# A change to a kernel

A Trainium2 kernel in raw Bass. Each change is traced through the code before it is run; then its result is given, and at the end why.

## The inputs

From the reference program:

~~~python
D_MODEL = 1024
BATCH = 1
SEQ = 512
DEPTH = 1
DEC_BATCH = 1
DEC_SEQ = 32
PAST_LEN = 256
CHUNK = 64
N_META = 16
D_CONV = D_MODEL
CONV_K = 31
N_HEADS = 16
HEAD_DIM = D_MODEL // N_HEADS
D_ATTN = N_HEADS * HEAD_DIM
D_FF = 4 * D_MODEL
Q_BLOCK = 128
EPS = 1e-6
ATTN_SCALE = HEAD_DIM ** -0.5
OFF_Q = 2 * D_CONV
OFF_K = OFF_Q + D_ATTN
OFF_V = OFF_K + D_ATTN
OFF_G = OFF_V + D_ATTN
D_IN = OFF_G + 2 * D_MODEL
kernel_name = "stickbreak_conformer_hybrid_step"
_drawn_inputs = setup_inputs
def setup_inputs(seed: int = 0) -> dict:
    key = jax.random.key(seed)
    ks = jax.random.split(key, 20)
    nrm = jax.random.normal
    f32 = jnp.float32
    return {
        "x_prompt": nrm(ks[0], (BATCH, SEQ, D_MODEL), f32),
        "x_sample": nrm(ks[1], (DEC_BATCH, DEC_SEQ, D_MODEL), f32),
        "cache_k": nrm(ks[2], (DEPTH, DEC_BATCH, PAST_LEN, N_HEADS, HEAD_DIM), f32),
        "cache_v": nrm(ks[3], (DEPTH, DEC_BATCH, PAST_LEN, N_HEADS, HEAD_DIM), f32),
        "cache_conv": 0.5 * nrm(ks[4], (DEPTH, DEC_BATCH, CONV_K - 1, D_CONV), f32),
        "meta": nrm(ks[5], (N_META, D_MODEL), f32),
        "g_mix": 1.0 + 0.1 * nrm(ks[6], (DEPTH, D_MODEL), f32),
        "w_in": nrm(ks[7], (DEPTH, D_MODEL, D_IN), f32) * D_MODEL ** -0.5,
        "w_dw": nrm(ks[8], (DEPTH, CONV_K, D_CONV), f32) * CONV_K ** -0.5,
        "b_dw": 0.02 * nrm(ks[9], (DEPTH, D_CONV), f32),
        "g_ln_conv": 1.0 + 0.1 * nrm(ks[10], (DEPTH, D_CONV), f32),
        "b_ln_conv": 0.02 * nrm(ks[11], (DEPTH, D_CONV), f32),
        "w_pw2": nrm(ks[12], (DEPTH, D_CONV, D_MODEL), f32) * D_CONV ** -0.5,
        "w_out": nrm(ks[13], (DEPTH, D_MODEL, D_MODEL), f32) * D_MODEL ** -0.5,
        "g_mlp": 1.0 + 0.1 * nrm(ks[14], (DEPTH, D_MODEL), f32),
        "w_up": nrm(ks[15], (DEPTH, D_MODEL, D_FF), f32) * D_MODEL ** -0.5,
        "w_down": nrm(ks[16], (DEPTH, D_FF, D_MODEL), f32) * D_FF ** -0.5,
        "g_final": 1.0 + 0.1 * nrm(ks[17], (D_MODEL,), f32),
    }
def setup_inputs(seed=0):
    import zlib
    import numpy as np
    out = dict(_drawn_inputs(seed))
    spreads = {}
    factors = {'b_dw': 4.637, 'b_ln_conv': 8.0}
    for name, (base, spread) in spreads.items():
        noise = np.random.default_rng([zlib.crc32(name.encode()), seed]).standard_normal(out[name].shape)
        drawn = base * np.exp(spread * noise) if base else spread * noise
        out[name] = __import__('jax').numpy.asarray(drawn.astype(out[name].dtype))
    for name, factor in factors.items():
        out[name] = (out[name] * factor).astype(out[name].dtype)
    return out
~~~

## The kernel

This version passes the check below. Parts that the changes do not touch are left out, as marked.

~~~python
from contextlib import ExitStack
import concourse.bass as bass
from concourse import mybir
P = 128
ACT = mybir.ActivationFunctionType
ALU = mybir.AluOpType
F32 = mybir.dt.float32
F32R = mybir.dt.float32r
BF16 = mybir.dt.bfloat16
D = 1024
KC = D // P
HEADS, HD = 16, 64
# ... lines 13 to 21 left out
KEYS = 5 * P
# ... lines 23 to 29 left out
T_Q, T_K, T_KC, T_V, T_VT, T_A, T_B, T_G = range(8)
# ... lines 31 to 44 left out
BACK = ((2 * P, P), (3 * P, P), (0, P), (P, P), (SEQ, DEC))
LAST_GROUP = N_GROUPS - 1
def build(nc, x_prompt, x_sample, cache_k, cache_v, cache_conv, meta, g_mix, w_in, w_dw, b_dw,
# ... lines 48 to 65 left out
    with ExitStack() as ctx:
        def sb(name, shape, dt=F32, where=ctx):
            return where.enter_context(nc.sbuf_tensor(name, shape, dt))
        def sem(name):
            return ctx.enter_context(nc.semaphore(name))
# ... lines 71 to 100 left out
        LOWER, UPPER = slice(0, P // 2), slice(P // 2, P)
# ... lines 102 to 104 left out
        sums, sums_both = ring_end(w_raw)[LOWER], ring_end(w_hi)
# ... lines 106 to 117 left out
        vT = sb("vT", [P, KEYS], where=loop)
# ... lines 119 to 148 left out
        q_twice = sb("q_twice", [P, 2, OUTTOK], F32R, where=loop)
        loop.close()
        post = ExitStack()
        gate_c = sb("gate_c", [P, KC, OUTTOK], where=post)
        part = sb("part", [P, 2, OUTTOK], where=post)
        rows_back = ExitStack()
        y_tok = sb("y_tok", [P, 5, D], where=rows_back)
        rows_back.close()
        s_hi = sb("s_hi", [P, KC, OUTTOK], F32R, where=post)
        s_lo = sb("s_lo", [P, KC, OUTTOK], F32R, where=post)
        post.close()
        mid.close()
        dense = ctx.enter_context(nc.psum_tensor("dense", [P, 2, 2, 512], F32))
        z = ctx.enter_context(nc.psum_tensor("z", [P, 4, 512], F32))
        pv = z[:, 3]
        rstd_x = z[:, 2:4].rearrange("p a c -> p (a c)")[:, 0:TOK]
        x_loaded = [sem(f"x_loaded{t}") for t in range(X_TILES)]
        rows_loaded = sem("rows_loaded")
        raw_loop = [sem(f"raw_loop{n}") for n in range(LOOP_UNITS)]
        raw_post = [sem(f"raw_post{n}") for n in range(4)]
        ck_loaded, cv_loaded = sem("ck_loaded"), sem("cv_loaded")
        hi_done = sem("hi_done")
        lo_done = [sem(f"lo_done{n}") for n in range(RING)]
        lo_first = [sem(f"lo_first{n}") for n in range(RING_LOOP)]
        lo_post = sem("lo_post")
        tile_done = sem("tile_done")
        emptied = [sem("emptied0"), sem("emptied1")]
        consts, mats = sem("consts"), sem("mats")
        rows_turned, rows_kept = sem("rows_turned"), sem("rows_kept")
        sq_done, root_done, diag_done, spread = (sem(n) for n in ("sq_done", "root_done", "diag_done", "spread"))
        fold_step, fold_done = sem("fold_step"), sem("fold_done")
        sums_step, sums_done, sumshi_done = sem("sums_step"), sem("sums_done"), sem("sumshi_done")
        eps_set, mean_kept = sem("eps_set"), sem("mean_kept")
        ln_step, rstd_done = sem("ln_step"), sem("rstd_done")
        n32_done, nhi_done, r_ready = sem("n32_done"), sem("nhi_done"), sem("r_ready")
        cur_done = sem("cur_done")
        qhi_done, khi_done = sem("qhi_done"), sem("khi_done")
        q_doubled = sem("q_doubled")
        a_kept, gb_abs, gb_exp, gb_ln, gb_log, gb_done = (sem(n) for n in ("a_kept", "gb_abs", "gb_exp", "gb_ln", "gb_log", "gb_done"))
        ga_abs, ga_exp, ga_ln, ga_log, ga_done = (sem(n) for n in ("ga_abs", "ga_exp", "ga_ln", "ga_log", "ga_done"))
        glu_done, tap_done, y_done = sem("glu_done"), sem("tap_done"), sem("y_done")
        q_kept, ckT_kept, k_kept, v_kept = sem("q_kept"), sem("ckT_kept"), sem("k_kept"), sem("v_kept")
# ... lines 191 to 196 stand in the diff
        sumy_done, mean_done, centred, ysq_done, ssum_done = (sem(n) for n in ("sumy_done", "mean_done", "centred", "ysq_done", "ssum_done"))
        var_done, u_done, silu_done, s_ready = (sem(n) for n in ("var_done", "u_done", "silu_done", "s_ready"))
        m_done, mhi_done, m_ready = (sem(n) for n in ("m_done", "mhi_done", "m_ready"))
        x2sq_done, x2sum_done, ss2_done = (sem(n) for n in ("x2sq_done", "x2sum_done", "ss2_done"))
        h2_ready, u32_done, uhi_done, u_ready = (sem(n) for n in ("h2_ready", "u32_done", "uhi_done", "u_ready"))
        fin_done = sem("fin_done")
        xg_done, turned, half_kept = sem("xg_done"), sem("turned"), sem("half_kept")
        parts_kept, xg_ahead, xg_last = sem("parts_kept"), sem("xg_ahead"), sem("xg_last")
        y_by_dve, y_by_act, y_out = sem("y_by_dve"), sem("y_by_act"), sem("y_out")
        zeroed = sem("zeroed")
        def tile(i, t):
            return X_TILES + LOOP_TILES * i + t
        LOOP_USES = N_LOOP // RING_LOOP - 1
        def lows_of_loop(i, u):
            return 16 * ((LOOP_UNITS // RING_LOOP) * i + u // RING_LOOP)
        LAST_LANDED = [16 * (LOOP_USES + 1)] * RING_LOOP + [16]
        def lows_of_post(g, n):
            return 4 * g + n + 1 - RING
        UNIT_TILE = (T_Q, T_K, T_V, T_A, T_B, T_G)
        def emptied_at(g, n):
            return X_EMPTIED[n % 2] + 2 * g + n // 2 + 1
        def psum2(slot, half):
            return dense[:, slot, :, 0:half]
        def cols2(ap, half):
            return ap.rearrange("p (h c) -> p h c", c=half)
        def bank(n, rows, cols):
            return pv[rows, cols] if n == 3 else z[rows, n, cols]
        xg7 = gate_c[:, 0, :]
        def part_out(n, p):
            return dense[:, n % 2, n // 2, 0:PARTS[p][1]]
        def part_cols(p):
            return slice(PARTS[p][0], PARTS[p][0] + PARTS[p][1])
        block = ctx.enter_context(nc.Block())
        @block.sync
        def _(sync):
            for t, dst, src in ((4, x_tok[0:META, 4, :], xp[4 * P - META:SEQ]), (4, x_tok[META:META + DEC, 4, :], xs),
                                (0, x_tok[0:META, 0, :], meta), (0, x_tok[META:P, 0, :], xp[0:P - META]),
                                (1, x_tok[:, 1, :], xp[P - META:2 * P - META]), (2, x_tok[:, 2, :], xp[2 * P - META:3 * P - META]),
                                (3, x_tok[:, 3, :], xp[3 * P - META:4 * P - META])):
                sync.dma_start(dst, src).then_inc(x_loaded[t], 16)
            for n, v in enumerate((g_mix, b_dw, g_ln_conv, b_ln_conv, g_mlp)):
                sync.dma_start(vec_rows[n * KC:(n + 1) * KC, :], v[0].rearrange("(k p) -> k p", p=P)).then_inc(rows_loaded, 16)
            sync.dma_start(vec_rows[5 * KC:, :], g_final.rearrange("(k p) -> k p", p=P)).then_inc(rows_loaded, 16)
            for a, b in ((0, 16), (16, PAD)):
                sync.dma_start(cw_rows[a:b, :], cache_conv[0, 0, a:b]).then_inc(rows_loaded, 16)
            for a, b in ((0, 16), (16, TAPS)):
                sync.dma_start(cw_rows[PAD + a:PAD + b, :], w_dw[0, a:b]).then_inc(rows_loaded, 16)
            BASE = [2 * KC, 3 * KC, 4 * KC, 0, KC, 6 * KC]
            def loads(i, first):
                for u in range(LOOP_UNITS):
                    if not first:
                        sync.wait_ge(lo_done[u % RING_LOOP], lows_of_loop(i, u) - 16)
                    elif u >= RING_LOOP:
                        sync.wait_ge(lo_first[u % RING_LOOP], LOW_PARTS)
                    sync.dma_start(w_raw[:, u % RING_LOOP], win_v[:, :, bass.ds(BASE[u] + i, 1), :].rearrange("p k n c -> p k (n c)")).then_inc(raw_loop[u], 16)
                    if u == 0:
                        if not first:
                            sync.wait_ge(ckT_kept, i)
                        sync.dma_start(ck_tok[:], ck_v[:, :, bass.ds(i, 1), :].rearrange("p t n c -> p t (n c)")).then_inc(ck_loaded, 16)
                    if u == 5:
                        if not first:
                            sync.wait_ge(pv_done, i)
                        sync.dma_start(cv_tok[:], cv_v[:, :, bass.ds(i, 1), :].rearrange("p t n c -> p t (n c)")).then_inc(cv_loaded, 16)
            loads(0, True)
            with sync.Fori(1, KC) as i:
                loads(i, False)
            for n in range(4):
                if n < RING_LOOP:
                    sync.wait_ge(lo_done[n], 16 * LOOP_USES)
                if n == RING_LOOP:
                    sync.wait_ge(splo_done, 4 * HEADS)
                sync.dma_start(w_raw[:, n], win_v[:, :, 5 * KC + n, :]).then_inc(raw_loop[n] if n < RING_LOOP else raw_post[n], 16)
            def load_group(g, view):
                for n in range(4):
                    sync.wait_ge(lo_post, lows_of_post(g - 1, n))
                    sync.dma_start(w_raw[:, n], view(n)).then_inc(raw_post[n], 16)
            for n in range(4):
                sync.wait_ge(lo_done[n], LAST_LANDED[n])
                sync.dma_start(w_raw[:, n], win_v[:, :, 5 * KC + 4 + n, :]).then_inc(raw_post[n], 16)
            for first_group, view in ((2, wpw_v), (4, wout_v)):
                with sync.Fori(0, 2) as j:
                    load_group(first_group + j, lambda n: view[:, :, bass.ds(4 * j + n, 1), :].rearrange("p k n c -> p k (n c)"))
            with sync.Fori(0, 2) as rr:
                with sync.Fori(0, 4) as j:
                    load_group(6 + 8 * rr + j, lambda n: wup_v[:, :, bass.ds(16 * rr + 4 * j + n, 1), :].rearrange("p k n c -> p k (n c)"))
                for half in range(2):
                    with sync.Fori(0, 2) as j:
                        load_group(10 + 2 * half + 8 * rr + j, lambda n: wdown_v[:, bass.ds(2 * rr + half, 1), :, bass.ds(4 * j + n, 1), :].rearrange("p r k n c -> p (r k) (n c)"))
            HALVES = (slice(0, D // 2), slice(D // 2, D))
            def row_tile(t, cols):
                first, rows = BACK[t]
                sync.dma_start(y_prompt[0, first:first + rows, cols], y_tok[0:rows, t, cols]).then_inc(y_out, 16)
            sync.wait_ge(y_by_dve, 2)
            row_tile(0, slice(0, D))
            sync.wait_ge(y_by_act, 2)
            row_tile(1, slice(0, D))
            sync.wait_ge(y_by_dve, 4)
            sync.dma_start(y_sample[0], y_tok[0:DEC, 4, :]).then_inc(y_out, 16)
            sync.wait_ge(y_by_act, 3)
            row_tile(3, HALVES[1])
            sync.wait_ge(y_by_dve, 5)
            row_tile(2, HALVES[1])
            sync.wait_ge(y_by_dve, 6)
            row_tile(2, HALVES[0])
            sync.wait_ge(y_out, 16 * 7)
        @block.gpsimd
        def _(pool):
            pool.memset(ident[:], 0.0).then_inc(consts, 1)
            pool.memset(ones[:], 1.0).then_inc(consts, 1)
            pool.memset(neg_diag[:], 0.0).then_inc(consts, 1)
            pool.memset(neg_last[:], 0.0).then_inc(consts, 1)
            pool.memset(mat_f[:], -1.0).then_inc(consts, 1)
            pool.memset(kT[:, TOK + META:KEYS], 0.0).then_inc(zeroed, 1)
            pool.memset(vT[:, TOK + META:KEYS], 0.0).then_inc(zeroed, 1)
            pool.memset(conv_in[:, 0:PAD], 0.0).then_inc(zeroed, 1)
            pool.memset(sum_y[:], 0.0).then_inc(zeroed, 1)
            done = 5
# ... lines 314 to 340 left out
            for s in range(RING_LOOP):
                pool.wait_ge(hi_done, s + 1)
                for part_ in range(LOW_PARTS):
                    ks = slice(part_ * KC // LOW_PARTS, (part_ + 1) * KC // LOW_PARTS)
                    pool.tensor_tensor(w_lo[:, s, ks], w_raw[:, s, ks], w_hi[:, s, ks].bitcast(F32), ALU.subtract).then_inc(lo_first[s], 1)
# ... lines 346 to 349 left out
            def low_post(g, n):
                pool.wait_ge(hi_done, N_LOOP + RING * g + n + 1)
                pool.tensor_tensor(w_lo[:, n], w_raw[:, n], w_hi[:, n].bitcast(F32), ALU.subtract).then_inc(lo_post, 1)
# ... lines 353 to 356 left out
        def _(pe):
# ... lines 358 to 365 left out
            def dense_unit(wslot, slot, m_hi, m_lo, c0, half, chunk_ready=None, out=None):
                for k in range(KC):
                    if chunk_ready is not None:
                        pe.wait_ge(chunk_ready[0], chunk_ready[1] + k)
                    mm = passes(wslot, dense[:, slot] if out is None else out, m_hi, m_lo, c0, half, k)
# ... lines 371 to 377 left out
            for j, t in enumerate(X_ORDER):
# ... lines 379 to 382 left out
                for k in range(KC):
                    mm = nc.tensor.transpose(dense[:, j % 2, k // 4, (k % 4) * P:(k % 4) * P + n], x_tok[0:n, t, k * P:(k + 1) * P], ident[0:n, 0:n])
# ... lines 385 to 393 left out
                mm = nc.tensor.matmul(rstd_x[:, t * P:t * P + n], ones[0:n, :], diag[0:n, t, 0:n], start=(t in (0, 4)), stop=True, skip_group_check=True)
            mm.then_inc(spread, 1)
            pe.wait_ge(rows_kept, 2)
            for _ in range(WARM_UP // 2):
                nc.tensor.matmul(z[:, 0, 0:P], ones[:], ones[:], start=True, stop=True)
            pe.wait_ge(mats, 5)
            def scores(i, hh, first=False):
                if first and hh == 0:
                    pe.wait_ge(v_kept, 1)
                if hh == 0:
                    pe.wait_ge(ckT_kept, i + 1)
                    pe.wait_ge(q_kept, i + 1)
                    pe.wait_ge(k_kept, i + 1)
                    pe.wait_ge(q_doubled, i + 1)
                def score(bank, off, keys, q0, q1):
                    return nc.tensor.matmul(z[:, bank, off:off + q1 - q0], keys, q_end[:, hh, q0 - SEQ + META:q1 - SEQ + META], start=False, stop=False, skip_group_check=True)
                def score_split(bank, off, j, q0):
                    for qp in (q_twice, q_low):
                        mm = nc.tensor.matmul(z[:, bank, off:off + SEQ - q0], k_both[:, hh, j * P:(j + 1) * P], qp[:, hh, q0:SEQ], start=False, stop=False, skip_group_check=True)
                    return mm
                def mask(bank, off, m, start=False):
                    nc.tensor.matmul(z[:, bank, off:off + m.shape[1]], ident_b[:], m, start=start, stop=False, skip_group_check=True)
                def masks_1():
                    mask(*KT[1][0:2], neg_diag[:], start=True)
                    mask(*LAST, neg_last[:])
                early = hh == 1 or first
                mask(0, 0, neg_diag[:, META:P], start=True)
                mask(*KT[2][0:2], neg_diag[:], start=True)
                mask(*KT[3][0:2], neg_diag[:])
                if early:
                    masks_1()
                score(*S_CACHE0, ckT[:, 0:P], SEQ, OUTTOK)
                score(*S_CACHE1, ckT[:, P:2 * P], SEQ, OUTTOK)
                score_split(0, 0, 0, 0).then_inc(z_scored, 1)
                for j in (2, 3):
                    bank, off, _, q0 = KT[j]
                    mm = score_split(bank, off, j, q0)
                mm.then_inc(z_scored, 1)
                if not early:
                    pe.wait_ge(mix_s_done, i)
                    masks_1()
                bank, off, _, q0 = KT[1]
# ... lines 436 to 442 stand in the diff
                    return mm
                def own(m, dst, n, src):
                    return add(m, dst, n, (sp_hi, sp_lo), (slice(None), src[0], slice(src[1], src[1] + n)))
                def summed(m, dst, n, src):
                    return add(m, dst, n, (sums_both,), (slice(None), src))
                n1, n2, n3 = (KT[j][2] for j in (1, 2, 3))
                own(tri, (0, 0), SEQ, (0, 0))
# ... lines 450 to 455 stand in the diff
                for part_ in (sp_hi, sp_lo):
                    twice = part_[:, LAST[0], LAST[1]:LAST[1] + N_LAST].unsqueeze(1).broadcast_to([P, 2, N_LAST])
                    nc.tensor.matmul(both, own_all[:], twice, start=False, stop=False, skip_group_check=True)
                summed(negones, (0, SEQ - n1), n1, S1)
                summed(negones, (1, n1 - n2), n2, S2).then_inc(cum_done, 1)
            def values(i, first=False):
                both = [(slice(hh * HD, (hh + 1) * HD), heads2[hh]) for hh in range(2)]
                pe.wait_ge(vtok_kept, i + 1)
                pe.wait_ge(cv_loaded, 16 * (i + 1))
                if not first:
                    pe.wait_ge(mix_done, i)
                pe.wait_ge(prob_done, 3 * (2 * i + 1) + 3)
                for n, (bank, off, cols, q0) in enumerate(KT):
                    for r, prob in both:
                        nc.tensor.matmul(pv[r, q0:SEQ], v_tok[:, n, r], prob[:, bank, off:off + cols], start=(n == 0), stop=False, skip_group_check=True)
                for r, prob in both:
                    nc.tensor.matmul(pv[r, SEQ - META:SEQ], v_tok[:, 4, r], prob[:, LAST[0], LAST[1]:LAST[1] + META], start=False, stop=True, skip_group_check=True)
                for n, ((bank, off), v) in enumerate(((S_CACHE0, cv_tok[:, 0]), (S_CACHE1, cv_tok[:, 1]), (S_OWN, v_tok[:, 4]))):
                    for r, prob in both:
                        mm = nc.tensor.matmul(z[r, 1, S_PV:S_PV + DEC], v[:, r], prob[:, bank, off:off + DEC], start=(n == 0), stop=(n == 2), skip_group_check=True)
                mm.then_inc(pv_done, 1)
            def turn_back(src, slot):
                for t in range(5):
                    mm = nc.tensor.transpose(dense[:, slot, t // 4, (t % 4) * P:(t % 4 + 1) * P], src[:, t * P:(t + 1) * P], ident[:])
                return mm
            def keys_back(i, slot):
                pe.wait_ge(glu_done, i + 1)
                turn_back(kT, slot)
                return nc.tensor.transpose(dense[0:92, slot, 1, P:2 * P], conv_in[:, CTX_CACHE - PAD:CTX_S + DEC], ident[:])
            def cache_keys(i, out):
                pe.wait_ge(ck_loaded, 16 * (i + 1))
                for t in range(2):
                    mm = nc.tensor.transpose(out[:, t * P:(t + 1) * P], ck_tok[:, t, :], ident[:])
                return mm
            def turn(i, prev=None):
                first = prev is None
                def unit(u, slot, out_only=False, out=None):
                    if first and u < RING_LOOP:
                        pe.wait_ge(lo_first[u], LOW_PARTS)
                    else:
                        pe.wait_ge(lo_done[u % RING_LOOP], lows_of_loop(i, u))
                    dense_unit(u % RING_LOOP, slot, r_hi, r_lo, META if out_only else 0, HALFO if out_only else HALF, out=out)
                if first:
                    for u in range(2):
                        claim(u, X_EMPTIED[u])
                    for k in range(KC):
                        pe.wait_ge(r_ready, k + 1)
                        if k % (KC // LOW_PARTS) == 0:
                            pe.wait_ge(lo_first[0], k * LOW_PARTS // KC + 1)
                        last_q = passes(0, dense[:, 0], r_hi, r_lo, META, HALFO, k)
                        if k == KC - 1:
                            last_q.then_inc(tile_done, 1)
                        if k % (KC // LOW_PARTS) == 0:
                            pe.wait_ge(lo_first[1], k * LOW_PARTS // KC + 1)
                        last_k = passes(1, dense[:, 1], r_hi, r_lo, 0, HALF, k)
                    last_k.then_inc(tile_done, 1)
                else:
                    pe.wait_ge(gb_log, i)
                    unit(0, 0, True)
                    pe.wait_ge(ga_log, i)
                    unit(1, 1)
                if first:
                    cache_keys(i, pv).then_inc(tile_done, 1)
                    unit(2, None, out=z[:, 0:2])
                else:
                    pe.wait_ge(q_kept, i + 1)
# ... lines 522 to 533 stand in the diff
                pe.wait_ge(vtok_kept, i + 1)
                unit(4, 0)
                cumulate(2 * i)
                pe.wait_ge(a_kept, i + 1)
                unit(5, 1, True)
                pe.wait_ge(prob_done, 6 * i + 3)
                scores(i, 1)
            turn(0)
            with pe.Fori(0, KC - 1) as before:
                turn(before + 1, before)
            def unit(g, n, m_hi, m_lo, ready=None):
                pe.wait_ge(lo_post, lows_of_post(g, n))
                claim(n % 2, X_EMPTIED[n % 2] + 2 * g + n // 2)
                dense_unit(n, n % 2, m_hi, m_lo, 0, HALFO, ready)
            def group(g, m_hi, m_lo, ready=None):
                for n in range(4):
                    unit(g, n, m_hi, m_lo, ready)
            def gate_conv(f):
                if f < RING:
                    pe.wait_ge(lo_done[f], LAST_LANDED[f])
                else:
                    pe.wait_ge(lo_post, lows_of_post(f // RING, f % RING))
                if f >= 3:
                    claim(f % 2, X_EMPTIED[f % 2] + f // 2)
                dense_unit(f % RING, f % 2, r_hi, r_lo, META, HALFO)
            pe.wait_ge(gb_log, KC)
            gate_conv(0)
            pe.wait_ge(ga_log, KC)
            gate_conv(1)
            claim(0, X_EMPTIED[0] + 1)
            keys_back(KC - 1, 0).then_inc(tile_done, 1)
            cumulate(2 * KC - 1)
            pe.wait_ge(ktok_kept, KC)
            gate_conv(2)
            values(KC - 1)
            gate_conv(3)
            pe.wait_ge(sumy_done, KC)
            pe.wait_ge(mix_s_done, KC)
            for h in range(2):
                mm = nc.tensor.matmul(z[:, h, 0:HALFO], ones[:], sum_y[:, h * HALFO:(h + 1) * HALFO], start=True, stop=True)
            mm.then_inc(mean_done, 1)
            for f in (4, 5):
                gate_conv(f)
# ... lines 577 to 587 left out
            unit(6, 0, s_hi, s_lo, (h2_ready, 1))
# ... lines 589 to 592 left out
            for n in range(1, 4):
                unit(6, n, s_hi, s_lo)
            def back(f, tiles):
                for t, b in tiles:
                    first, rows = BACK[t]
                    src = xg7[:, first:first + rows] if f == KC - 1 else xT[:, f, META + first:META + first + rows]
# ... lines 599 to 606 left out
            def square_sums(src, cols, tiles, start, stop):
                for n, t in enumerate(tiles):
                    first, rows = BACK[t]
                    mm = nc.tensor.matmul(cols[0:rows, n:n + 1], n32[:, src, first:first + rows], ones[:, 0:1], start=(start and n == 0), stop=stop, skip_group_check=True)
                return mm
            for rr in range(2):
# ... lines 613 to 619 left out
                else:
                    for f in range(4):
                        unit(20, f, *u_parts[1], (u_ready, 3 * KC + 1) if f == 0 else None)
# ... lines 623 to 671 left out
            sums_b = dense[0:P, 0, 0, 0:2]
# ... lines 673 to 682 left out
        def _(act):
# ... lines 684 to 730 left out
            def softplus_logs(head, hh, between=None):
                ez = heads2[hh]
                def a(n):
                    b, c = BANKS[n], BANK_COLS[BANKS[n]]
                    act.wait_ge(z_scored, 3 * head + n + 1)
                    nc.scalar.activation(ez[:, b, 0:c], z[:, b, 0:c], ACT.Abs).then_inc(abs_done, 1)
                def e(n):
                    b, c = BANKS[n], BANK_COLS[BANKS[n]]
                    act.wait_ge(abs_done, 3 * head + n + 1)
                    nc.scalar.activation(ez[:, b, 0:c], ez[:, b, 0:c], ACT.Exp, scale=-1.0).then_inc(exp_done, 1)
                def l(n):
                    b, c = BANKS[n], BANK_COLS[BANKS[n]]
                    act.wait_ge(exp_done, 3 * head + n + 1)
                    nc.scalar.activation(ez[:, b, 0:c], ez[:, b, 0:c], ACT.Ln, bias=1.0).then_inc(log_done, 1)
                def h(n):
                    b, c = BANKS[n], BANK_COLS[BANKS[n]]
                    if b == S_OWN[0]:
                        act.wait_ge(fold_done, head + 1)
                    else:
                        act.wait_ge(sp_done, 3 * head + n + 1)
                    nc.scalar.activation(sp_hi[:, b, 0:c], ez[:, b, 0:c], ACT.Copy).then_inc(sphi_done, 1)
                def hs(_):
                    act.wait_ge(sums_done, head + 1)
                    nc.scalar.activation(sums_both[LOWER], sums, ACT.Copy).then_inc(sumshi_done, 1)
# ... lines 755 to 758 left out
            def probabilities(head, hh):
                prob = heads2[hh]
                act.wait_ge(cum_done, head + 1)
# ... lines 762 to 769 left out
            def unturn(tile_n, dst, slot):
                act.wait_ge(tile_done, tile_n)
                nc.scalar.activation(dst[:, 0:4, :].rearrange("p t c -> p (t c)"), dense[:, slot, 0, :], ACT.Copy)
                return nc.scalar.activation(dst[:, 4, :], dense[:, slot, 1, 0:P], ACT.Copy)
# ... lines 774 to 778 left out
            def keys_kept(i, tile_n, slot):
                act.wait_ge(kv_out, 16 * (8 * i + 3))
                unturn(tile_n, k_tok, slot)
                nc.scalar.activation(glu_tok[:], dense[0:92, slot, 1, P:2 * P], ACT.Copy).then_inc(ktok_kept, 1)
            def keys_out(i):
                act.wait_ge(ktok_kept, i + 1)
# ... lines 785 to 787 left out
            def turn(i, prev=None):
                first = prev is None
# ... lines 790 to 793 left out
                for hh, r in enumerate(HEAD_ROWS):
                    nc.scalar.activation(q_end[r, hh, :], dense[r, 0, 1, HALFO - META - DEC:HALFO], ACT.Copy, scale=HD ** -0.5)
                for hh, r in enumerate(HEAD_ROWS):
                    nc.scalar.activation(cols2(q_twice[r, hh, :], HALFO), dense[r, 0, :, 0:HALFO], ACT.Copy, scale=HD ** -0.5).then_inc(qhi_done, 1)
                act.wait_ge(tile_done, tile(i, T_K) + 1)
                for hh, r in enumerate(HEAD_ROWS):
                    nc.scalar.activation(cols2(k_both[r, hh, :], HALF), dense[r, 1, :, 0:HALF], ACT.Copy).then_inc(khi_done, 1)
                act.wait_ge(tile_done, tile(i, T_KC) + 1)
                nc.scalar.activation(ckT[:], pv[:, 0:2 * P] if first else dense[:, 0, 1, 2 * P:4 * P], ACT.Copy).then_inc(ckT_kept, 1)
                if not first:
# ... lines 804 to 811 left out
                if not first:
                    keys_out(prev)
                high_ahead(5)
                def values_out():
                    if not first:
# ... lines 817 to 889 left out
            def post(first, last, body):
                with act.Fori(first, last) as g:
                    post_group(g, lambda n: body(g, 4 * (g - first) + n, n))
# ... lines 893 to 986 left out
            row_scales(dense[0:P, 0, 0, 0:2], ((P, slice(2, 4)),), 1)
# ... lines 988 to 993 left out
        def _(dve):
# ... lines 995 to 998 left out
            for j, t in enumerate(X_ORDER):
                n = P if t < 4 else META + DEC
                dve.wait_ge(tile_done, j + 1)
                nc.vector.tensor_copy(xT[:, :, t * P:t * P + n], dense[:, j % 2].rearrange("p h (k c) -> p (h k) c", c=P)[:, :, 0:n]).then_inc(emptied[j % 2], 1)
# ... lines 1003 to 1008 left out
            def normalise():
                for k in range(KC + 1):
# ... lines 1011 to 1014 left out
                    if k >= 1:
                        dve.wait_ge(nhi_done, k)
                        nc.vector.tensor_tensor(r_lo[:, k - 1, :], n32[:, (k - 1) % 2, :], r_hi[:, k - 1, :].bitcast(F32), ALU.subtract).then_inc(r_ready, 1)
# ... lines 1018 to 1038 left out
            def attn_gate(i):
                dve.wait_ge(ga_ln, i + 1)
                nc.vector.scalar_tensor_tensor(cols2(gate_a[:], HALFO), psum2(1, HALFO), 0.0, cols2(gate_a[:], HALFO), ALU.min, ALU.subtract).then_inc(ga_log, 1)
# ... lines 1042 to 1044 left out
                nc.vector.scalar_tensor_tensor(y_cur[:, 0:SEQ], acc[:, 0, 0:SEQ], bdw_cur[:, 0:1], acc[:, 1, 0:SEQ], ALU.add, ALU.add)
                nc.vector.scalar_tensor_tensor(y_cur[:, SEQ:], acc[:, 0, CONV_COLS - DEC:], bdw_cur[:, 0:1], acc[:, 1, CONV_COLS - DEC:], ALU.add, ALU.add).then_inc(y_done, 1)
                dve.wait_ge(y_done, i + 1)
                nc.vector.tensor_tensor(sum_y[:], sum_y[:], y_cur, ALU.add).then_inc(sumy_done, 1)
            CONV = [range(a, b) for a, b in ((0, 8), (8, 11), (11, 12), (12, 21), (21, 24), (24, 28), (28, 29), (29, TAPS))]
            def turn(i, prev=None):
                first = prev is None
                def conv_before(n):
                    if not first:
                        conv(prev, CONV[n])
                def softplus_sum(head, n, hh):
                    sp = heads2[hh]
                    b, c = BANKS[n], BANK_COLS[BANKS[n]]
                    dve.wait_ge(log_done, 3 * head + n + 1)
                    nc.vector.scalar_tensor_tensor(sp[:, b, 0:c], z[:, b, 0:c], 0.0, sp[:, b, 0:c], ALU.max, ALU.add).then_inc(sp_done, 1)
                def softplus_low(head, n, hh):
                    sp = heads2[hh]
                    b, c = BANKS[n], BANK_COLS[BANKS[n]]
                    dve.wait_ge(sphi_done, 3 * head + n + 1)
                    nc.vector.tensor_tensor(sp_lo[:, b, 0:c], sp[:, b, 0:c], sp_hi[:, b, 0:c].bitcast(F32), ALU.subtract).then_inc(splo_done, 1)
                n1, n2, n3 = (KT[j][2] for j in (1, 2, 3))
                o3 = KT[3][1]
                def tile_sums(head, hh):
                    sp = heads2[hh]
                    dve.wait_ge(sp_done, 3 * head + 3)
                    b0, o0 = S_CACHE0
                    b1, o1 = S_CACHE1
                    folded = sp[UPPER, S_OWN[0], S_OWN[1]:S_OWN[1] + DEC]
                    nc.vector.tensor_tensor(folded, sp[LOWER, b0, o0:o0 + DEC], sp[LOWER, b1, o1:o1 + DEC], ALU.add)
                    nc.vector.tensor_tensor(cache_half[UPPER], sp[UPPER, b0, o0:o0 + DEC], sp[UPPER, b1, o1:o1 + DEC], ALU.add).then_inc(fold_step, 1)
                    dve.wait_ge(fold_step, head + 1)
                    nc.vector.tensor_tensor(folded, folded, cache_half[UPPER], ALU.add).then_inc(fold_done, 1)
                    nc.vector.tensor_tensor(sums[:, S2], sp[LOWER, 2, 0:n2], sp[UPPER, 2, 0:n2], ALU.add)
                    nc.vector.tensor_tensor(sums[:, S3], sp[LOWER, 2, o3:o3 + n3 + DEC], sp[UPPER, 2, o3:o3 + n3 + DEC], ALU.add)
                    nc.vector.tensor_tensor(sums[:, S1], sp[LOWER, 1, 0:n1], sp[UPPER, 1, 0:n1], ALU.add).then_inc(sums_step, 1)
                    dve.wait_ge(sums_step, 3 * head + 1)
                    last = sums[:, S2.stop - META:S2.stop]
                    nc.vector.tensor_tensor(last, last, sp[LOWER, 1, LAST[1]:LAST[1] + META], ALU.add).then_inc(sums_step, 1)
                    dve.wait_ge(sums_step, 3 * head + 2)
                    ends = sums[:, S2.stop - n3:S2.stop]
                    nc.vector.tensor_tensor(ends, ends, sums[:, S3.start:S3.start + n3], ALU.add).then_inc(sums_step, 1)
                    dve.wait_ge(sums_step, 3 * head + 3)
                    ends = sums[:, S1.stop - n2:S1.stop]
# ... lines 1088 to 1094 stand in the diff
                    nc.vector.tensor_copy(dst[:, TOK:TOK + META], src[:, 0, 0:META]).then_inc(kept, 1)
                for hh, r in enumerate(HEAD_ROWS):
# ... lines 1097 to 1102 stand in the diff
                    nc.vector.tensor_tensor(cols2(k_both[other, hh, :], HALF), dense[r, 1, :, 0:HALF], cols2(k_both[r, hh, :].bitcast(F32), HALF), ALU.subtract)
                dve.wait_ge(tile_done, tile(i, T_KC) + 1)
# ... lines 1105 to 1111 stand in the diff
                conv_before(5)
                for n in range(3):
                    softplus_sum(2 * i, n, 0)
                    if n == 0:
                        conv_before(6)
                tile_sums(2 * i, 0)
                for n in range(3):
                    softplus_low(2 * i, n, 0)
                sums_low(2 * i)
                conv_before(7)
                if not first:
                    conv_end(prev)
                n = bass.ds(i, 1)
                nc.vector.tensor_copy(cw_cur[:], cw[:, n, :].rearrange("p n c -> p (n c)"))
                nc.vector.tensor_copy(bdw_cur[:], vecs[:, bass.ds(B_DW * KC + i, 1)])
                nc.vector.tensor_copy(conv_in[:, CTX_CACHE:CTX_S], cw[:, n, 0:PAD].rearrange("p n c -> p (n c)")).then_inc(cur_done, 1)
                dve.wait_ge(gb_ln, i + 1)
                nc.vector.scalar_tensor_tensor(cols2(gate_b[:], HALF), psum2(0, HALF), 0.0, cols2(gate_b[:], HALF), ALU.min, ALU.subtract).then_inc(gb_log, 1)
                dve.wait_ge(gb_done, i + 1)
                nc.vector.tensor_tensor(conv_in[:, PAD:CTX_CACHE], a_sb[:, 0:META + SEQ], gate_b[:, 0:META + SEQ], ALU.mult)
                nc.vector.tensor_tensor(conv_in[:, CTX_S:], a_sb[:, META + SEQ:], gate_b[:, META + SEQ:], ALU.mult).then_inc(glu_done, 1)
                dve.wait_ge(glu_done, i + 1)
                dve.wait_ge(cur_done, i + 1)
                conv(i, CONV[0])
                attn_gate(i)
                conv(i, CONV[1])
                for n in range(3):
                    softplus_sum(2 * i + 1, n, 1)
# ... lines 1140 to 1149 stand in the diff
            gate_mix(KC - 1)
            nc.vector.memset(sum_sq[:], 0.0).then_inc(mean_kept, 1)
            dve.wait_ge(mean_done, 1)
            nc.vector.tensor_scalar(cols2(rstd[:, 0:OUTTOK], HALFO), z[:, 0:2, 0:HALFO], 1.0 / D, None, ALU.mult).then_inc(mean_kept, 1)
            dve.wait_ge(mean_kept, 2)
            for k in range(KC + 1):
                if k < KC:
                    nc.vector.tensor_tensor(yconv[:, k, :], yconv[:, k, :], rstd[:, 0:OUTTOK], ALU.subtract).then_inc(centred, 1)
                if k >= 1:
                    dve.wait_ge(ysq_done, k)
                    if k >= 2:
                        dve.wait_ge(ssum_done, k - 1)
                    nc.vector.tensor_tensor(sum_sq[:], sum_sq[:], part[:, (k - 1) % 2, :], ALU.add).then_inc(ssum_done, 1)
            dve.wait_ge(rstd_done, 1)
            for k in range(KC + 1):
                if k < KC:
                    nc.vector.scalar_tensor_tensor(yconv[:, k, :], yconv[:, k, :], vec(G_LN, k), rstd[:, 0:OUTTOK], ALU.mult, ALU.mult).then_inc(u_done, 1)
                if k >= 1:
                    dve.wait_ge(nhi_done, KC + k)
                    nc.vector.tensor_tensor(s_lo[:, k - 1, :], n32[:, (k - 1) % 2, 0:OUTTOK], s_hi[:, k - 1, :].bitcast(F32), ALU.subtract).then_inc(s_ready, 1)
            with dve.Fori(2, 4) as g:
                for n in range(4):
                    f = 4 * (g - 2) + n
                    fs = bass.ds(f, 1)
                    flat = "p n c -> p (n c)"
                    dve.wait_ge(tile_done, FIRST_POST + 4 * g + n + 1)
                    if n == 0:
                        dve.wait_ge(gates_done, 4)
                    nc.vector.tensor_tensor(cols2(part[:, n % 2, :], HALFO), psum2(n % 2, HALFO), cols2(gate_c[:, fs, :].rearrange(flat), HALFO), ALU.mult)\
                        .then_inc(emptied[n % 2], 1)
                    dve.wait_ge(emptied[n % 2], emptied_at(g, n))
                    nc.vector.tensor_tensor(n32[:, n % 2, 0:OUTTOK], part[:, n % 2, :], mixed[:, fs, :].rearrange(flat), ALU.add).then_inc(m_done, 1)
                    dve.wait_ge(mhi_done, f + 1)
                    nc.vector.tensor_tensor(r_lo[:, fs, 0:OUTTOK].rearrange(flat), n32[:, n % 2, 0:OUTTOK], r_hi[:, fs, 0:OUTTOK].rearrange(flat).bitcast(F32), ALU.subtract)\
                        .then_inc(m_ready, 1)
            def residual(tile_n, slot, x_cur):
                dve.wait_ge(tile_done, tile_n)
                nc.vector.tensor_tensor(cols2(x_cur, HALFO), psum2(slot, HALFO), cols2(x_cur, HALFO), ALU.add).then_inc(emptied[slot], 1)
            def add_square(count):
                dve.wait_ge(x2sq_done, count)
                nc.vector.tensor_tensor(n32[:, 1, 0:OUTTOK], n32[:, 1, 0:OUTTOK], n32[:, 0, 0:OUTTOK], ALU.add).then_inc(x2sum_done, 1)
            dve.wait_ge(m_ready, KC)
            nc.vector.memset(n32[:, 1, :], 0.0).then_inc(mean_kept, 1)
            dve.wait_ge(mean_kept, 3)
            with dve.Fori(4, 6) as g:
                for n in range(4):
# ... lines 1196 to 1200 left out
                    nc.vector.scalar_tensor_tensor(s_lo[:, fs, :].rearrange("p n c -> p (n c)"), x_cur, vecs[:, bass.ds(G_MLP * KC + f, 1)],
                                                   s_hi[:, fs, :].rearrange("p n c -> p (n c)").bitcast(F32), ALU.mult, ALU.subtract).then_inc(h2_ready, 1)
                    add_square(f + 1)
            def up(g, g0, n, half):
# ... lines 1205 to 1213 left out
                nc.vector.tensor_tensor(lo[:, fs, 0:OUTTOK].rearrange("p n c -> p (n c)"), n32[:, n % 2, 0:OUTTOK],
                                        hi[:, fs, 0:OUTTOK].rearrange("p n c -> p (n c)").bitcast(F32), ALU.subtract).then_inc(u_ready, 1)
# ... lines 1216 to 1290 left out
_OUTS = [(1, SEQ, D), (1, DEC, D), (1, 1, META + SEQ, HEADS, HD), (1, 1, META + SEQ, HEADS, HD), (1, 1, PAD, D),
         (1, 1, DEC, HEADS, HD), (1, 1, DEC, HEADS, HD), (1, 1, PAD, D)]
# ... lines 1293 to 1307 left out
~~~

## The check

Each version is built for the chip and then run in the instruction-level simulator with its race detector on. The run must end, and the outputs must be finite and agree with the reference within bounds. A version can fail by a data race, a semaphore race, a deadlock, NaN or inf, wrong values, a read of memory that it has not written, or a refusal by the build. The simulator fills memory that was never written with NaN and refuses most reads of bytes that still belong to an earlier tile.

## Change 1, to the kernel above

~~~diff
--- before.py
+++ after.py
@@ -191,6 +191,7 @@
         vtok_kept, ktok_kept, glutok_kept = sem("vtok_kept"), sem("ktok_kept"), sem("glutok_kept")
         z_scored, abs_done, exp_done, log_done = sem("z_scored"), sem("abs_done"), sem("exp_done"), sem("log_done")
         sp_done, sphi_done, splo_done = sem("sp_done"), sem("sphi_done"), sem("splo_done")
+        sumslo_done = sem("sumslo_done")
         cum_done, prob_done, pv_done = sem("cum_done"), sem("prob_done"), sem("pv_done")
         mix_s_done, mix_done, gates_done = sem("mix_s_done"), sem("mix_done"), sem("gates_done")
         kv_out = sem("kv_out")
@@ -436,7 +437,7 @@
                 score_split(bank, off, 1, q0)
                 score(*LAST, kT[:, 4 * P:5 * P], SEQ - META, OUTTOK).then_inc(z_scored, 1)
             def cumulate(head):
-                pe.wait_ge(splo_done, 4 * head + 4)
+                pe.wait_ge(splo_done, 3 * head + 3)
                 def add(m, dst, n, parts, src):
                     for part_ in parts:
                         mm = nc.tensor.matmul(z[:, dst[0], dst[1]:dst[1] + n], m[:], part_[src], start=False, stop=False, skip_group_check=True)
@@ -450,6 +451,7 @@
                 own(tri, (2, 0), BANK_COLS[2], (2, 0))
                 own(tri, (1, 0), n1, (1, 0))
                 own(own_own, LAST, N_LAST, LAST)
+                pe.wait_ge(sumslo_done, head + 1)
                 summed(negones, (2, n2 - n3), n3 + DEC, S3)
                 apart = S_CACHE1[1] - S_CACHE0[1]
                 both = z[:, 2, BANK_COLS[2] - 2 * apart:BANK_COLS[2]].rearrange("p (a c) -> p a c", c=apart)[:, :, apart - N_LAST:apart]
@@ -522,12 +524,10 @@
                     keys_back(prev, 0)
                     cache_keys(i, dense[:, 0, 1, 2 * P:4 * P]).then_inc(tile_done, 1)
                     cumulate(2 * i - 1)
-                    pe.wait_ge(k_kept, i + 1)
-                    unit(2, 1)
+                    pe.wait_ge(ktok_kept, i)
+                    unit(2, 0)
                     values(prev)
                 scores(i, 0, first)
-                if not first:
-                    pe.wait_ge(ktok_kept, i)
                 pe.wait_ge(v_kept, i + 1)
                 turn_back(vT, 0).then_inc(tile_done, 1)
                 unit(3, 1)
@@ -1088,7 +1088,7 @@
                     nc.vector.tensor_tensor(ends, ends, sums[:, S2], ALU.add).then_inc(sums_done, 1)
                 def sums_low(head):
                     dve.wait_ge(sumshi_done, head + 1)
-                    nc.vector.tensor_tensor(sums_both[UPPER], sums, sums_both[LOWER].bitcast(F32), ALU.subtract).then_inc(splo_done, 1)
+                    nc.vector.tensor_tensor(sums_both[UPPER], sums, sums_both[LOWER].bitcast(F32), ALU.subtract).then_inc(sumslo_done, 1)
                 def keep_keys(t, src, dst, kept):
                     dve.wait_ge(tile_done, tile(i, t) + 1)
                     nc.vector.tensor_copy(cols2(dst[:, 0:TOK], HALF), src[:, :, 0:HALF])
@@ -1097,6 +1097,8 @@
                     dve.wait_ge(qhi_done, 2 * i + 1 + hh)
                     mm = nc.vector.scalar_tensor_tensor(cols2(q_low[r, hh, :], HALFO), dense[r, 0, :, 0:HALFO], HD ** -0.5, cols2(q_twice[r, hh, :].bitcast(F32), HALFO), ALU.mult, ALU.subtract)
                 mm.then_inc(q_kept, 1)
+                if not first:
+                    sums_low(2 * i - 1)
                 conv_before(2)
                 for hh, (r, other) in enumerate(zip(HEAD_ROWS, reversed(HEAD_ROWS))):
                     dve.wait_ge(khi_done, 2 * i + 1 + hh)
@@ -1105,7 +1107,7 @@
                 nc.vector.tensor_copy(cols2(kT[:, 0:TOK], HALF), psum2(1, HALF))
                 nc.vector.tensor_copy(kT[:, TOK:TOK + META], dense[:, 1, 0, 0:META]).then_inc(k_kept, 1)
                 conv_before(3)
-                keep_keys(T_V, z[:, 0:2] if first else dense[:, 1], vT, v_kept)
+                keep_keys(T_V, z[:, 0:2] if first else dense[:, 0], vT, v_kept)
                 conv_before(4)
                 if not first:
                     gate_mix(prev)
@@ -1140,10 +1142,11 @@
                 tile_sums(2 * i + 1, 1)
                 for n in range(3):
                     softplus_low(2 * i + 1, n, 1)
-                sums_low(2 * i + 1)
             turn(0)
             with dve.Fori(0, KC - 1) as before:
                 turn(before + 1, before)
+            dve.wait_ge(sumshi_done, 2 * KC)
+            nc.vector.tensor_tensor(sums_both[UPPER], sums, sums_both[LOWER].bitcast(F32), ALU.subtract).then_inc(sumslo_done, 1)
             for taps in CONV[2:]:
                 conv(KC - 1, taps)
             conv_end(KC - 1)
~~~

### Trace

1. The hunks in order.
 (a) A new semaphore `sumslo_done`.
 (b) `cumulate` waits `splo_done` at `3 * head + 3` in place of `4 * head + 4`.
 (c) `cumulate` waits `sumslo_done` at `head + 1` before its first `summed`, which reads `sums_both`.
 (d) In PE `turn`, unit 2 goes from dense slot 1 to slot 0; its wait changes from `k_kept` to `ktok_kept`, and the later `ktok_kept` wait goes.
 (e) `sums_low` increments `sumslo_done` in place of `splo_done`.
 (f) On DVE, `sums_low(2 * i - 1)` now runs in the next turn, after `q_kept`.
 (g) `keep_keys(T_V, ...)` reads `dense[:, 0]` in place of `dense[:, 1]`.
 (h) The end-of-turn `sums_low(2 * i + 1)` goes, and a copy of it for head 15 follows the loop.

2. Hunks (a), (b) and (e): the totals of `splo_done`. Before the change, `softplus_low` gave three increments per head and `sums_low` one, so head 0 ended at 4, which is `4 * head + 4`. After it, head 0 ends at 3, head 1 at 6 and head 15 at 48. `cumulate` asks for 3, 6, ..., 48, so its own wait is consistent. `sumslo_done` goes to 1 with head 0, 2 with head 1 and 16 with head 15.

3. Are there other readers of `splo_done`? One printed line on the sync queue has it: `if n == RING_LOOP: sync.wait_ge(splo_done, 4 * HEADS)`. No hunk touches it. `HEADS, HD = 16, 64`, so it asks for 64. The heads processed are 2 per turn over KC = 1024 / 128 = 8 turns, which is 16. The old total was 16 * 4 = 64, exactly the constant. The new total is 16 * 3 = 48, and 64 is not reached from the printed increments.

4. Is that line reached? It sits in `for n in range(4)`, so it needs RING_LOOP below 4; its definition is left out. `LAST_LANDED = [16 * (LOOP_USES + 1)] * RING_LOOP + [16]` is indexed with n in 0 to 3, so its length RING_LOOP + 1 must be at least 4, and RING_LOOP is at least 3. `UNIT_TILE` has six entries, and `lows_of_loop` uses `LOOP_UNITS // RING_LOOP` as the number of passes per slot: with 3 this is 2, and six units divide evenly; with 4 the count would be 1 while slots 0 and 1 are used twice. The separate `[16]` entry is the fourth slot, loaded once after the loop. So RING_LOOP is 3, and at n = 3 the wait is executed. It protects the `sums` bytes, which lie in `ring_end(w_raw)`, from the load into `w_raw[:, 3]`.

5. Could an unseen line raise `splo_done` by 16 more? The old total matched the constant exactly, from the printed increments alone, and the diff adds none. The two sites that increment it are `softplus_low` and the former `sums_low`; the copy after the loop increments `sumslo_done`. The ceiling is 48.

6. What follows from the stall? Sync stops before `sync.dma_start(w_raw[:, n], ...)` for n = 3, whose `raw_post[0]` therefore stays at 0. No later DMA on that queue is issued: not gates 4 to 7, not `wpw`, not the output rows. On the PE, `gate_conv(3)` waits `lo_done[3]` at `LAST_LANDED[3]` = 16, the count of the low part of the weights that this load brings. So the PE stops there too, and nothing later can raise `splo_done`. The hang is certain on every schedule. The remaining places are read to see whether anything comes sooner.

7. Hunk (d): does unit 2 overwrite slot 0 while it is still being read? In turn i, `keys_back(prev, 0)` fills slot 0 with the kT transposes in bank 0 and in columns 0 to 127 of half 1, then the conv context in 128 to 255; `cache_keys` fills columns 256 to 511 of half 1. ACT reads these: the `ckT` copy with `ckT_kept`, and `keys_kept`, whose final copy of `glu_tok` raises `ktok_kept`. Unit 2 writes columns 0 to 279 of both halves, so it meets 24 columns of the cache-key data also. The wait `ktok_kept >= i` covers the tile copies of turn i, if the call is that of turn i's predecessor: the first count comes in turn 1, when i is 1. The `ckT` copy is printed earlier on ACT than the left-out lines 804 to 811, where the `keys_kept` call presumably sits. The Trainium skill's page on PSUM says that ScalarE's queue is strict FIFO, so the earlier copy is ahead of the count if that place is right. The call itself is not shown, so this is left at that.

8. Can the new wait form a cycle with `ktok_kept`? ACT needs the transposes' `tile_done`, which precede `cumulate(2 * i - 1)` on the PE, and the `kv_out` count of earlier output DMAs. Neither depends on unit 2 from the printed lines. `cumulate` itself now needs `sumslo_done` of 2i. DVE gives that after `q_kept` of turn i, which needs only unit 0 and ACT's `qhi_done`; `sumshi_done >= 2i` comes from head 2i - 1. No cycle shows.

9. Slot 1 after the move: it holds the k tile until unit 3. `scores(i, 0)` waits `k_kept >= i + 1` before unit 3 writes it, and `k_kept` is raised by DVE after the `k_both` low part and both kT copies. ACT's `khi_done` copies are waited for by DVE before that. Closed by the `k_kept` wait in `scores`.

10. Hunk (g): DVE reads unit 2 from slot 0 after `tile_done` of T_V, matching the new slot; the PE waits `v_kept >= i + 1` before `turn_back(vT, 0)` overwrites slot 0. In turn 0 the value still comes from `z[:, 0:2]`. Consistent.

11. Hunks (f) and (h): are `sums` still the bytes of head 2i - 1 at the delayed subtraction? The next `tile_sums(2 * i, 0)` is later on the same DVE queue, and the next `hs` needs its `sums_done`. For i = 1 the call handles head 1, for i = 7 head 13, and the copy after the loop handles head 15 with `2 * KC` = 16. Even heads keep their old call. The operand form is unchanged, so legality is unaffected.

12. Weighing. The slot swap and the moved subtraction hold together on the printed lines, with one ordering left in unseen ACT code. The renamed count does not: the sync queue's `4 * HEADS` stays at 64 while the semaphore ends at 48. The forecast is that all of the loop runs, then sync waits for ever and PE `gate_conv(3)` starves behind it: a deadlock.

Verdict before the run: it deadlocks (chance of passing: 2 in 100).

### Result

The version deadlocked.

~~~text
DeadlockException: Deadlock detected!
simulate(): machine quiescent with 10 timeline(s) still parked — deadlock:
  The program has branches, so an instruction said to be still to come may never run.
  Core 0: SP is stuck at I-156 (DMACopy, kernel.py:269): splo_done (Sem181) is 48 and must be >= 64. Everything found on this core that adds to it has run; DVE I-6171 (TensorTensor, kernel.py:1064) is the last in program order.
  Core 0: DVE is stuck at I-6227 (TensorScalarPtr, kernel.py:1156): mean_done (Sem191) is 0 and must be >= 1. PE I-1848 (Matmult, kernel.py:573) would add 1, but comes 51 instructions after I-1796, where PE is stuck.
  Core 0: ACT is stuck at I-4851 (EventSemaphore, just before kernel.py:688): raw_post3 (Sem115) is 0 and must be >= 16. SP I-156 (DMACopy, kernel.py:269) would add 16, but SP is stuck at it; 6 more instructions would add to it.
  Core 0: PE is stuck at I-1796 (EventSemaphore, just before kernel.py:364): lo_done3 (Sem122) is 0 and must be >= 16. PL I-647 (DMACopy, kernel.py:341) would add 16, but PL is stuck at it.
  Core 0: PL is stuck at I-647 (DMACopy, kernel.py:341): hi_done (Sem118) is 51 and must be >= 52. ACT I-4853 (Activation, kernel.py:690) would add
~~~

## Trying a fix

Step 3 found it: SP's `splo_done` is 48 and must reach 64, the untouched `4 * HEADS`. Step 6's `raw_post[0]` should be `raw_post[3]`, ACT's line. The load must follow the last read of `sums`, so its wait needs `sumslo_done` at `HEADS`; `3 * HEADS` would miss that.

~~~diff
--- before.py
+++ after.py
@@ -266,5 +266,5 @@
                     sync.wait_ge(lo_done[n], 16 * LOOP_USES)
                 if n == RING_LOOP:
-                    sync.wait_ge(splo_done, 4 * HEADS)
+                    sync.wait_ge(sumslo_done, HEADS)
                 sync.dma_start(w_raw[:, n], win_v[:, :, 5 * KC + n, :]).then_inc(raw_loop[n] if n < RING_LOOP else raw_post[n], 16)
             def load_group(g, view):
~~~

`sumslo_done` ends at 16, its last increment coming from the subtraction after the loop. That subtraction reads `sums` and itself waits for ACT's last copy through `sumshi_done`, so the load into `w_raw[:, 3]` follows both readers. DVE had already passed it in the failing run. The risk is a fault in the later phases that the stall hid, likely small since the change touches none of them. Chance of passing: 91 in 100.

The patched version passed the check.

The run confirms that the wait is met and nothing after it fails; the patched version was not run on a chip. The patch cures the fault: the load again follows the last subtraction, now the one after the loop, and the change is kept whole. That the load lands on `sums` follows trace step 4 and rests on the left-out definition of `ring_end`. The slot move and the delayed subtraction were run to the end only together with the patch.

## Why change 1 failed

The rule, from the code, is that a `wait_ge` target must lie within what all its increments deliver, and that the last counted one must follow the access it guards. Before the change the fourth increment per head, from `sums_low`, did both. A chip would hang as well: the increments do not exist, and the Trainium skill's page on debugging hangs lists unsatisfiable semaphore waits as a usual cause.

The trace in hindsight. The forecast was right and for the right cause; step 3 decided it, with step 5 confirming the ceiling. Step 6 is false in its `raw_post[0]`, as the try says.

The result settles step 4's inference that RING_LOOP is 3, step 5's question about unseen increments, and step 8's about a cycle within the loop, since all the loop's increments arrived. Step 7 rested on left-out ACT lines for the `ktok_kept` order; the patched version carries the same slot move and passed.

To carry over. When increments are moved from one semaphore to a new one, look up every wait on the old semaphore on every queue and recount its target, final totals such as `4 * HEADS` included, and see whether the wait must go to the new semaphore to follow the access it guards.
